# A change to a kernel

A Trainium2 kernel in Tile. Each change is traced through the code before it is run; then its result is given, and at the end why.

## The inputs

From the reference program:

~~~python
D_MODEL = 1024
BATCH = 1
SEQ = 256
DEPTH = 2
N_HEADS_A = 8
HEAD_DIM_A = 64
KV_LATENT = 256
IDX_HEADS = 8
IDX_DIM = 64
TOPK_MAX = 256
Q_BLOCK = 128
SSM_D_INNER = 1024
SSM_HEADS = 16
SSM_HEAD_DIM = SSM_D_INNER // SSM_HEADS
SSM_GROUPS = 2
SSM_STATE = 128
SSM_CONV = 4
SSM_CHUNK = 128
SC_WIDTH = D_MODEL
SC_CONV = 3
D_FF = -(-8 * D_MODEL // (3 * 256)) * 256
EPS = 1e-6
A_SIZES = (N_HEADS_A * HEAD_DIM_A, KV_LATENT, IDX_HEADS * IDX_DIM, IDX_DIM, IDX_HEADS)
B_SIZES = (SSM_D_INNER, SSM_D_INNER + 2 * SSM_GROUPS * SSM_STATE, SSM_HEADS)
D_IN_EVEN = sum(A_SIZES) + sum(B_SIZES)
D_OUT_EVEN = N_HEADS_A * HEAD_DIM_A + SSM_D_INNER
DEPTH_2 = 1
HEAD_DIM = 64
FOX_HEADS = 8
SWA_HEADS = 8
SWA_KV_HEADS = 2
SWA_GROUP = SWA_HEADS // SWA_KV_HEADS
WINDOW = 128
ROPE_THETA = 10000.0
N_GROUPS = 8
EXPERTS_PER_GROUP = 8
N_EXPERTS = N_GROUPS * EXPERTS_PER_GROUP
TOP_K = 2
D_EXPERT = D_MODEL // 2
MOE_BLOCK = 128
FOX_W = FOX_HEADS * HEAD_DIM
N_IN = sum(IN_SPLITS)
def setup_inputs(seed=0):
    out = dict(first_inputs(seed))
    for name, value in second_inputs(seed + 1).items():
        if name != "x":
            out[name + "_2"] = value
    return out
def setup_inputs(seed=0):
    import zlib
    import numpy as np
    out = dict(_drawn_inputs(seed))
    spreads = {}
    factors = {'l0_kv_norm': 5.283,
     'l1_ffn_norm': 3.944,
     'b_gate_2': 8.0,
     'attn_sinks_2': 5.156,
     'b_group_2': 8.0,
     'b_expert_2': 7.894,
     'l0_conv_b': 2.671,
     'l0_ssm_norm': 3.369}
    for name, (base, spread) in spreads.items():
        noise = np.random.default_rng([zlib.crc32(name.encode()), seed]).standard_normal(out[name].shape)
        drawn = base * np.exp(spread * noise) if base else spread * noise
        out[name] = __import__('jax').numpy.asarray(drawn.astype(out[name].dtype))
    for name, factor in factors.items():
        out[name] = (out[name] * factor).astype(out[name].dtype)
    return out
~~~

## The kernel

This version passes the check below. Parts that the changes do not touch are left out, as marked.

~~~python
from contextlib import ExitStack
import itertools
import numpy as np
import concourse.bass as bass
import concourse.tile as tile
from concourse import mybir
F32 = mybir.dt.float32
F32R = mybir.dt.float32r
BF16 = mybir.dt.bfloat16
I32 = mybir.dt.int32
AF = mybir.ActivationFunctionType
ALU = mybir.AluOpType
AX = mybir.AxisListType
PSUM = bass.MemoryType.PSUM
P = 128
T = 256
D = 1024
# ... lines 18 to 25 left out
NE = 64
# ... lines 27 to 35 left out
DBANK = "wk"
NLAST = 3
MAGIC = 1.5 * 2.0 ** 23
TWO_PI = (6.28125, 0.0019350051879882812, 2 * np.pi - 6.28125 - 0.0019350051879882812)
KEPT_COLS = [
    ("ident", 128), ("iota4", 128), ("rev", 8), ("g_ffn2", 8), ("g_moe", 8), ("g_fin2", 8), ("brout", 72),
# ... lines 42 to 53 left out
    at, o = {}, 0
    for n, w in cols:
        at[n] = (o, w)
# ... lines 57 to 66 left out
class Turn:
    units = HALVES
    def __init__(self, net, gain, head=None):
        self.net, self.gain = net, gain
# ... lines 71 to 73 left out
        self.ss = net.sm.tile([P, 2], F32, tag="ss", name="ss")
    def part(self, b, cols):
        net, nc = self.net, self.net.nc
        k0, k1 = (c // P for c in cols)
        ps = net.flip(b, range(k0, k1))
# ... lines 79 to 81 left out
        nc.scalar.activation(self.xh[:, ks, dst], xg, AF.Copy)
# ... lines 83 to 85 left out
    def done(self, b):
        self.net.square(self.ss, b)
    def rstd(self):
        return self.net.rstd_of(self.net.sm, self.ss, 2, D, "rstd")
class FinalTurn(Turn):
    def __init__(self, net):
        super().__init__(net, net.gain2)
        self.ss2 = net.sm.tile([P, 2], F32, tag="ss", name="ss2")
    def done(self, b):
        super().done(b)
        x = self.net.x[:, b]
        self.net.nc.vector.tensor_tensor(x, x, self.net.fn, op=ALU.mult)
        self.net.square(self.ss2, b)
class Routing:
# ... lines 100 to 102 left out
    def __init__(self, net):
        self.net, mp = net, net.moe
# ... lines 105 to 107 left out
        net.keys = mp.tile([P, 2, 2], F32, name="keys")
        self.rstd = mp.tile([P, 2], F32, name="rstd3")
        self.ss = mp.tile([P, 2], F32, name="ss3")
        self.lg = mp.tile([P, 2, 72], F32, name="lg")
        self.xT = [mp.tile([P, KT, P], F32, tag="xe", name="xT3", bufs=2) for _ in range(2)]
        self.ps, self.rest = {}, {}
    def part(self, b, cols):
        net, nc = self.net, self.net.nc
        k0, k1 = (c // P for c in cols)
        ps = net.flip(b, range(k0, k1))
# ... lines 118 to 121 left out
    def use(self, b, cols):
        net, nc = self.net, self.net.nc
        if not cols[0]:
            self.ps[b] = net.wk()
        for k in range(cols[0] // P, cols[1] // P):
            self.last = nc.tensor.matmul(self.ps[b][:, :72], self.xT[b][:, k], self.wr[:, k],
# ... lines 128 to 131 left out
    def done(self, b):
        net, nc = self.net, self.net.nc
        net.square(self.ss, b)
        rstd = net.rstd_of(net.moe, self.ss[:, b:b + 1], 1, D, self.rstd[:, b:b + 1])
# ... lines 136 to 141 left out
    def rows(self, b, cols):
        net, nc = self.net, self.net.nc
        c0, c1 = cols
        x = net.x[:, b, c0:c1].rearrange("p (q j) -> p j q", j=8)
        if b:
            rest = self.xT[0][:, c0 // P:c1 // P].rearrange("p k t -> p (k t)")
# ... lines 148 to 150 left out
        g = net.xg[b][0][:, :, c0 // 8:c1 // 8]
        nc.scalar.activation(g, x, AF.Copy)
        nc.vector.tensor_tensor(rest, x, g, op=ALU.subtract)
    def rows2(self, b, cols):
        nc, rest = self.net.nc, self.rest[b, cols]
        g = [t[:, :, cols[0] // 8:cols[1] // 8] for t in self.net.xg[b]]
        nc.scalar.activation(g[1], rest, AF.Copy)
        nc.vector.tensor_tensor(g[2], rest, g[1], op=ALU.subtract)
class Net:
# ... lines 160 to 166 left out
    def c(self, name, a=0, b=None):
        cst, (o, w) = next((t, at[name]) for t, at in ((self.kept, KO), (self.cst, DO), (self.cst0, LO)) if name in at)
        return cst[:, o + a:o + (w if b is None else b)]
# ... lines 170 to 172 left out
    def chunk(self, src, n=1024):
# ... lines 174 to 179 left out
        nc.sync.dma_start(raw[:, :n], src)
        hi = self.parts.tile([P, 1024], F32R, tag="whi", name="whi")
        lo = self.parts.tile([P, 1024], F32R, tag="wlo", name="wlo")
        nc.scalar.activation(hi[:, :n], raw[:, :n], AF.Copy)
# ... lines 184 to 187 left out
        mm(ps, sh, mh, start=start, stop=False, **kw)
        mm(ps, sh, ml, start=False, stop=False, **kw)
        mm(ps, sl, mh, start=False, stop=stop, **kw)
    def acc(self):
        return self.psA.tile([P, 512], F32, tag="acc", name="acc")
    def wk(self):
        return self.psB.tile([P, 512], F32, tag="wk", name="wk")
    def btype(self, srcs, xh, xl, first=None, ps=None):
        ps = self.acc() if ps is None else ps
# ... lines 197 to 222 left out
    def row_of(self, cols, dst):
        n = len(cols)
        ps = self.wk()
        for i, col in enumerate(cols):
            self.nc.tensor.matmul(ps[:, i * P:(i + 1) * P], col.to_broadcast([P, P]), self.c("ident"),
                                  start=True, stop=True)
        self.nc.scalar.copy(dst, ps[:, :n * P])
    def out_chunk(self, src, accs, yh, yl, kt, first):
        hi, lo = self.chunk(src)
# ... lines 232 to 236 left out
    def residual(self, accs, b, cols, scale=None):
        nc, (c0, c1) = self.nc, cols
        xs, acc = self.x[:, b, c0:c1], accs[b][c0 // 512][:, c0 % 512:c0 % 512 + c1 - c0]
        if scale is None:
            nc.vector.tensor_tensor(xs, acc, xs, op=ALU.add)
        else:
            nc.vector.scalar_tensor_tensor(xs, acc, scale[:, b:b + 1], xs, op0=ALU.mult, op1=ALU.add)
    def out_last(self, srcs, ys, accs, first, turn, scale=None, loaded=None):
        parts = [self.chunk(src) for src in srcs]
# ... lines 246 to 248 left out
        for b in range(2):
            for cols in units[b]:
                half, n, sl = cols[0] // 512, 0, slice(*cols)
                for (hi, lo), (yh, yl, kt) in zip(parts, ys):
                    self.mm3(accs[b][half][:, cols[0] - 512 * half:cols[1] - 512 * half],
                             yh[:, kt, b * P:b * P + P], yl[:, kt, b * P:b * P + P],
                             hi[:, sl], lo[:, sl], first and n == 0, n == len(ys) - 1,
                             skip_group_check=cols[0] % 512 > 0)
                    n += 1
                if not b:
                    self.residual(accs, b, cols, scale)
# ... lines 260 to 266 left out
        for cols in units[1]:
            with self.tc.high_priority(offset=HURRY):
                self.residual(accs, 1, cols, scale)
# ... lines 270 to 275 left out
    def square(self, ss, b):
        junk = self.xt.tile([P, D], BF16, tag="xg", name="junk", bufs=2)
        self.nc.scalar.activation(junk, self.x[:, b], AF.Square, accum_out=ss[:, b:b + 1])
    def flip(self, b, ks):
        ps = self.wk()
        for i, k in enumerate(ks):
            self.nc.tensor.transpose(ps[:, i * P:i * P + P], self.x[:, b, k * P:k * P + P], self.c("ident"))
# ... lines 283 to 289 left out
        nc.vector.tensor_tensor(rest, ps, b[0], op=ALU.subtract)
# ... lines 291 to 300 left out
    def head_pairs(self, q4):
        return [([4 * q4 + par, 4 * q4 + 2 + par], slice(par * 64, par * 64 + 64),
                 self.wk().rearrange("p (h s) -> p h s", h=2)) for par in range(2)]
    def attend(self, pool, b, qT, kT, v, vcol, mask, oh, ol, bias=None, sinks=None):
# ... lines 305 to 307 left out
        def scores(q4):
            pairs = self.head_pairs(q4)
            for _, _, ps in pairs:
                nc.tensor.matmul(ps[:, :, :ns], self.negI, mask[:, None, :ns].to_broadcast([P, 2, ns]),
                                 start=True, stop=False)
            if bias is not None:
                for hs, _, ps in pairs:
# ... lines 315 to 321 left out
        def softmax(hs, rows, ps):
# ... lines 323 to 329 left out
            for j in range(2):
                nc.scalar.activation(pt[:, j, :ns], ps[:, j, :ns], AF.Exp, bias=mx[:, 1, j:j + 1], scale=0.125,
                                     accum_out=mx[:, 2, j:j + 1])
# ... lines 333 to 340 left out
        def values(pairs):
            pTs = []
            for hs, rows, pt in pairs:
                tp = self.wk()
                for j in range(2):
                    for s in range(nb):
                        i = j * nb + s
                        nc.tensor.transpose(tp[:, i * P:i * P + P], pt[:, j, s * P:s * P + P], self.c("ident"))
# ... lines 349 to 351 left out
            for j in range(2):
                for s in range(nb):
                    for (hs, rows, _), pT in zip(pairs, pTs):
# ... lines 355 to 358 left out
        oT = self.wk()
# ... lines 360 to 363 left out
        nc.scalar.activation(oh[:, :4, dst], o3, AF.Copy)
        nc.vector.tensor_tensor(ol[:, :4, dst], o3, oh[:, :4, dst].bitcast(F32), op=ALU.subtract)
    def begin(self, ctx, dense):
# ... lines 367 to 374 left out
        self.sm = dense.enter_context(tc.tile_pool(name="small", bufs=2))
# ... lines 376 to 380 left out
    def load_consts(self, op):
# ... lines 382 to 386 left out
        nc.vector.tensor_scalar(self.negI, self.c("ident"), -BIG, None, op0=ALU.mult)
# ... lines 388 to 390 left out
        for n, _ in KEPT16:
# ... lines 392 to 394 left out
    def layer0(self, turn):
        tc, nc, d = self.tc, self.nc, self.d
        with ExitStack() as ctx:
# ... lines 398 to 405 left out
            nc.scalar.activation(warm, self.mhalf, AF.Copy)
            idle = op.tile([P, 256], BF16, name="idle")
            nc.vector.memset(idle, 0.0)
            self.busy(idle, NWARM, idle[:, :P])
            g0 = []
            for q in range(4):
# ... lines 412 to 416 left out
                for k in range(2 * q, 2 * q + 2):
                    g, src = ga[:, k:k + 1], xr[:, (k % 4) * T:(k % 4) * T + T]
                    nc.scalar.activation(xh[:, k], src, AF.Copy, scale=g)
                    nc.vector.scalar_tensor_tensor(xl[:, k], src, g, xh[:, k].bitcast(F32),
# ... lines 421 to 426 left out
            ss = self.sm.tile([P, 2], F32, tag="ss", name="ss")
            self.square(ss, 0)
            junk = self.xt.tile([P, D], BF16, tag="xg", name="junk", bufs=2)
            nc.vector.scalar_tensor_tensor(junk, self.x[:, 1], 1.0, self.x[:, 1], op0=ALU.mult, op1=ALU.mult,
                                           accum_out=ss[:, 1:2])
            rstd = self.rstd_of(self.sm, ss, 2, D, "rstd")
# ... lines 433 to 446 left out
            with tc.tile_pool(name="dsa", bufs=1) as dp:
# ... lines 448 to 463 left out
                for b in range(2):
                    r = rstd[:, b:b + 1]
                    nc.scalar.activation(ckv[:, b], accs[b][:, :256], AF.Copy, scale=r)
# ... lines 467 to 470 left out
                    junk = self.xt.tile([P, D], BF16, tag="xg", name="junk", bufs=2)
                    nc.scalar.activation(junk[:, :256], ckv[:, b], AF.Square, accum_out=ssk[:, b:b + 1])
# ... lines 473 to 475 left out
                ps = self.wk()
                for b in range(2):
                    nc.vector.tensor_scalar(ckv[:, b], ckv[:, b], rk[:, b:b + 1], None, op0=ALU.mult)
                for c in range(2):
                    for b in range(2):
                        nc.tensor.transpose(ps[:, c * T + b * P:c * T + b * P + P], ckv[:, b, c * P:c * P + P],
                                            self.c("ident"))
# ... lines 483 to 486 left out
                wkv = [self.ring.tile([P, 1024], F32, tag="raw", name="wukv") for _ in range(2)]
# ... lines 488 to 492 left out
                for h2 in range(2):
                    ps = self.wk()
# ... lines 495 to 500 left out
                for b in range(2):
                    ps = self.wk()
# ... lines 503 to 517 left out
                for b in range(2):
# ... lines 519 to 522 left out
                    for q4 in range(2):
# ... lines 524 to 528 left out
                        for hs, _, ps in pairs:
# ... lines 530 to 538 left out
                for _ in range(TOPK // 8):
# ... lines 540 to 555 left out
    def steps(self, op, dtr, dt, a, eb):
# ... lines 557 to 565 left out
        ps = self.wk()
# ... lines 567 to 573 left out
        ps = self.wk()
# ... lines 575 to 580 left out
    def mamba_in(self, xh, xl, rb2, xs, zs, bc, cb, eb):
        nc, d, cv = self.nc, self.d, self.cv
        above4 = self.m_above[:, None, :].to_broadcast([P, 4, P])
        def conv(i):
# ... lines 585 to 590 left out
            for m in range(2):
                ct = {4: 8, 5: 10}.get(i, (i - 6) * 2) + m
                w = [self.c("convw", ct * 4 + j, ct * 4 + j + 1) for j in range(4)]
                nc.scalar.activation(ca[:, m], xp[:, m, 0:T], AF.Copy, scale=w[0])
# ... lines 595 to 598 left out
        def cbt(g):
            ps = self.acc() if DBANK == "acc" else self.wk()
# ... lines 601 to 609 left out
        def decays(q):
            for i, (l, eo, masked) in enumerate(((0, 0, True), (1, 2, False), (1, 1, True))):
                ps = self.acc() if q < 2 and DBANK == "acc" else self.wk()
# ... lines 613 to 625 left out
    def mamba(self, ctx, xs, zs, cb, dt, decays, yah, yal, turn):
        tc, nc, d, cv = self.tc, self.nc, self.d, self.cv
        mp = ctx.enter_context(tc.tile_pool(name="mam", bufs=1))
# ... lines 629 to 631 left out
        for g in range(2):
            for b in range(2):
                ps = self.wk()
                for i in range(4):
                    nc.tensor.transpose(ps[:, i * P:i * P + P], xs[:, g * 4 + i, b * P:b * P + P], self.c("ident"))
# ... lines 637 to 642 left out
        ss = mp.tile([P, 4], F32, name="ssg")
        def scan(q):
# ... lines 645 to 658 left out
            nc.scalar.activation(sq, y, AF.Square)
            for i in range(2):
                ct = 2 * q + i
                g = self.c("ssmn", ct, ct + 1)
                nc.scalar.activation(yh[:, ct], y[:, i], AF.Copy, scale=g)
# ... lines 664 to 666 left out
        def group(g):
            sq = [scan(2 * g), scan(2 * g + 1)]
            ps = self.wk()
# ... lines 670 to 673 left out
            nc.scalar.copy(ss[:, 2 * g:2 * g + 2], ps[:, :2])
            return self.rstd_of(mp, ss[:, 2 * g:2 * g + 2], 2, 512, f"rg{g}")
        def project(c0, uh, ul, k0, scale, turn=None):
            accs = [[self.acc(), self.acc()] for _ in range(2)]
            turn = turn and turn()
            self.out_last([d["l0_out"][2 * c0 + c] for c in range(4)], [(uh, ul, k0 + c) for c in range(4)], accs,
                          True, turn, scale)
# ... lines 681 to 688 left out
    def log1p_exp_neg_abs(self, pool, out, x, t):
# ... lines 690 to 692 left out
        nc.scalar.activation(e, t, AF.Exp, scale=-1.0)
# ... lines 694 to 708 left out
    def ffn_head(self, w):
        def head(turn):
            turn.parts = [self.chunk(self.d[w + "_gu"][c]) for c in range(4)]
            turn.ps0 = self.wk()
# ... lines 713 to 715 left out
    def ffn(self, turn, w, nxt):
        tc, nc, d = self.tc, self.nc, self.d
        with tc.tile_pool(name="ffn", bufs=2) as fp:
            rstd = turn.rstd()
            accs = [[self.acc(), self.acc()] for _ in range(2)]
            ps = [turn.ps0, self.wk()]
# ... lines 722 to 725 left out
            for b in range(2):
                s = fp.tile([P, 2, T], F32, tag="s", name="s")
                nc.scalar.activation(s[:, 0], ps[b][:, :256], AF.Silu, scale=rstd[:, b:b + 1])
                nc.vector.tensor_tensor(h[:, b], ps[b][:, 256:], s[:, 0], op=ALU.mult)
            def split(h):
                hh = fp.tile([P, 2, T], F32R, tag="hh", name="hh")
                hl = fp.tile([P, 2, T], F32R, tag="hl", name="hl")
                nc.scalar.activation(hh, h, AF.Copy)
                nc.vector.tensor_tensor(hl, h, hh.bitcast(F32), op=ALU.subtract)
                return hh, hl
            def flip(h):
                ps = self.wk()
                for m in range(2):
                    for b in range(2):
                        nc.tensor.transpose(ps[:, m * T + b * P:m * T + b * P + P], h[:, b, m * P:m * P + P],
                                            self.c("ident"))
                return split(ps.rearrange("p (m t) -> p m t", m=2))
            def up(i):
                src = d[w + "_gu_b"]
                s = fp.tile([P, 2, T], F32, tag="s", name="s")
                h = fp.tile([P, 2, T], F32, tag="h", name="h")
                self.btype2(s, src[4 * i:4 * i + 2], turn.xx, self.wk)
                nc.vector.tensor_tensor(s, s, rb2, op=ALU.mult)
                nc.scalar.activation(s, s, AF.Silu)
                self.btype2(h, src[4 * i + 2:4 * i + 4], turn.xx, self.wk)
# ... lines 751 to 754 left out
            else:
                self.fn = fp.tile([P, D], F32, name="fn", bufs=1)
                nc.sync.dma_start(self.fn, d["final_norm"].partition_broadcast(P))
# ... lines 758 to 765 left out
            last = step(new)
            ys = [(hh, hl, 0), (hh, hl, 1), (*last, 0), (*last, 1)]
# ... lines 768 to 770 left out
    def layer1(self, turn, nxt):
        tc, nc, d = self.tc, self.nc, self.d
        with tc.tile_pool(name="l1", bufs=2) as lp:
# ... lines 774 to 780 left out
            for i in range(4):
# ... lines 782 to 789 left out
                for m in range(2):
                    ct = 2 * i + m
                    w = [self.c("c1w", ct * 3 + j, ct * 3 + j + 1) for j in range(3)]
                    nc.scalar.activation(cv[:, m], u[:, m, 0:T], AF.Copy, scale=w[0])
# ... lines 794 to 800 left out
                nc.scalar.activation(yh[:, 2 * i:2 * i + 2], y, AF.Copy)
                nc.vector.tensor_tensor(yl[:, 2 * i:2 * i + 2], y, yh[:, 2 * i:2 * i + 2].bitcast(F32),
                                        op=ALU.subtract)
            accs = [[self.acc(), self.acc()] for _ in range(2)]
# ... lines 805 to 809 left out
    def angles(self, pool):
# ... lines 811 to 815 left out
        cs = self.cpool.tile([P, 2, 2, 32], F32, name="cs")
# ... lines 817 to 826 left out
        nc.vector.tensor_scalar(cs[:, 1], ang, lim, -lim, op0=ALU.min, op1=ALU.max)
        nc.vector.tensor_scalar(n, ang, np.pi / 2, -2 * np.pi, op0=ALU.is_gt, op1=ALU.mult)
        nc.vector.scalar_tensor_tensor(ang, ang, np.pi / 2, n, op0=ALU.add, op1=ALU.add)
        nc.vector.tensor_scalar(cs[:, 0], ang, lim, -lim, op0=ALU.min, op1=ALU.max)
        nc.scalar.activation(cs, cs, AF.Sin)
        self.cs = cs
# ... lines 833 to 842 left out
    def mixer(self, turn):
        tc, nc, d = self.tc, self.nc, self.d
        gates_pool = tc.tile_pool(name="b2", bufs=1)
        with gates_pool as gp:
# ... lines 847 to 849 left out
            with tc.tile_pool(name="att2", bufs=1) as ap:
                xh, xl = turn.xh, turn.xl
                r1, ss = turn.rstd(), turn.ss2
                rr = self.sm.tile([P, 2], F32, tag="rr", name="rr")
                nc.vector.tensor_tensor(rr, r1, r1, op=ALU.mult)
                nc.vector.tensor_tensor(ss, ss, rr, op=ALU.mult)
                r2 = self.rstd_of(self.sm, ss, 2, D, "r2")
# ... lines 857 to 863 left out
                for b in range(2):
# ... lines 865 to 867 left out
                    nc.scalar.activation(qk[:, b, 512:], ps[b][:, 8:136], AF.Copy, scale=r)
                    nc.scalar.activation(vs[:, b], ps[b][:, 136:264], AF.Copy, scale=r)
# ... lines 870 to 877 left out
                ps = self.wk()
# ... lines 879 to 887 left out
                for b in range(2):
                    nc.scalar.activation(qk[:, b, :512], ps[b], AF.Copy, scale=rr[:, b:b + 1])
# ... lines 890 to 893 left out
                    co, si = (self.cs[:, i, b, None, :].to_broadcast([P, 10, 32]) for i in range(2))
# ... lines 895 to 900 left out
                    tp = self.wk()
                    for i in range(4):
                        nc.tensor.transpose(tp[:, i * P:i * P + P], ro[:, i * P:i * P + P], self.c("ident"))
                    nc.scalar.copy(qsT[:, :, b * P:b * P + P], tp.rearrange("p (a t) -> p a t", a=4))
                    tp = self.wk()
                    for i in range(2):
                        for par in range(2):
                            nc.tensor.matmul(tp[par * 64:par * 64 + 64, i * P:i * P + P],
                                             ro[:, 512 + i * 64:576 + i * 64], self.c("ident"), start=True, stop=True)
# ... lines 910 to 921 left out
                for b in range(2):
                    nc.scalar.activation(vf[:, b], ps[b], AF.Copy, scale=rr[:, b:b + 1])
# ... lines 924 to 929 left out
            for b in range(2):
                nc.scalar.activation(self.x[:, b], self.x[:, b], AF.Copy, scale=r1[:, b:b + 1])
# ... lines 932 to 946 left out
            for i in range(2):
                for s in range(2):
                    if i == 0 and s == 1:
                        self.slot(NMID - 1, mid[NMID - 1])
                    for j in range(2):
                        hi, lo = self.chunk(d["b2_proj"][4 * s + 2 * i + j])
                        h3, l3 = (t.rearrange("p (k n) -> p k n", k=4) for t in (hi, lo))
                        ps = self.wk()
                        for m in range(2):
                            c0 = m * P
                            for k in range(4):
                                self.mm3(ps[:, m * T:m * T + T], h3[:, k, c0:c0 + P], l3[:, k, c0:c0 + P],
# ... lines 959 to 961 left out
                for j in range(2):
# ... lines 963 to 965 left out
                    nc.scalar.activation(mh[:, sl], g, AF.Copy)
                    nc.vector.tensor_tensor(ml[:, sl], g, mh[:, sl].bitcast(F32), op=ALU.subtract)
        accs = [[self.acc(), self.acc()] for _ in range(2)]
# ... lines 969 to 972 left out
        last = range(8 - NLAST, 8)
        self.out_last([d["b2_out"][c] for c in last], [(mh, ml, c) for c in last], accs, False, turn,
# ... lines 975 to 977 left out
    def slot(self, i, t=None):
# ... lines 979 to 981 left out
        e, w = divmod(i, 3)
        parts = 4 if i == 3 * NE - 1 else 1
        n = 4096 // parts
        for c in range(parts):
            self.nc.sync.dma_start(t[:, c * n:c * n + n], self.d["wx"][e, w, :, c * n:c * n + n])
        self.pieces[i] = t
    def open_moe(self):
        self.moe = self.outer.enter_context(self.tc.tile_pool(name="moe", bufs=1, side="right", reuse_waits="tile"))
        self.wr = self.moe.tile([P, KT, 72], F32, name="wr")
        self.nc.sync.dma_start(self.wr, self.d["w_rout"])
    def late_slots(self):
        self.open_slots("mid2", range(NMID, NRING))
        self.slot(NRING, self.ringslot)
        self.rows0 = self.outer.enter_context(
            self.tc.tile_pool(name="rows0", bufs=1, side="right", reuse_waits="tile"))
# ... lines 997 to 1003 left out
        tiles = {}
# ... lines 1005 to 1015 left out
    def route(self, rp, lg):
# ... lines 1017 to 1032 left out
        self.busy(self.x[:, 0, :256], 2, top.rearrange("p b j -> p (b j)"))
# ... lines 1034 to 1039 left out
        eb = rp.tile([P, 2, NE], BF16, name="eb")
# ... lines 1041 to 1044 left out
        rk = rp.tile([P, 2, NE], F32, name="rk")
        ps = self.wk()
        nc.tensor.matmul(ps[:, :NE], self.c16("stri"), eb[:, 0], start=True, stop=True)
        nc.tensor.matmul(ps[:, NE:2 * NE], self.c16("ones"), eb[:, 0], start=True, stop=False)
        self.ranked = nc.tensor.matmul(ps[:, NE:2 * NE], self.c16("stri"), eb[:, 1], start=False, stop=True)
        nc.vector.scalar_tensor_tensor(rk, ps[:, :2 * NE].rearrange("p (b e) -> p b e", b=2), 1.0, eb,
# ... lines 1051 to 1054 left out
    def gates(self, rp):
# ... lines 1056 to 1061 left out
        for b in range(2):
            nc.scalar.activation(eg[:, b], lg[:, b, :8], AF.Exp, bias=ng[:, b:b + 1], accum_out=sg[:, b:b + 1])
# ... lines 1064 to 1084 left out
        es = [rp.tile([P, 2, NE], F32, name=f"e{i}") for i in range(2)]
# ... lines 1086 to 1088 left out
        gt = rp.tile([P, 2, NE], F32, name="gt")
# ... lines 1090 to 1095 left out
        ps = self.wk()
        for b in range(2):
            nc.tensor.matmul(ps[:NE, 0:1], eb[:, b], self.c16("ones", 0, 1), start=b == 0, stop=b == 1)
        thr = rp.tile([NE, 7], F32, name="thr")
        more = rp.tile([NE, 1], F32, name="more")
        more16 = rp.tile([NE, 1], BF16, name="more16")
        nc.vector.tensor_scalar(thr, self.c("iota4", 0, 7)[:NE], 32.0, None, op0=ALU.mult)
        nc.vector.tensor_scalar(thr, thr, ps[:NE, 0:1], 0.0, op0=ALU.is_lt, op1=ALU.add, accum_out=more)
        nc.vector.tensor_copy(more16, more)
        ps = self.wk()
        mb = more16.to_broadcast([NE, P])
        nc.tensor.matmul(ps[:, :NE], mb, self.c16("stri")[:NE, :NE], start=True, stop=True)
        nc.tensor.matmul(ps[:, NE:2 * NE], mb, self.c16("tri")[:NE, :NE], start=True, stop=True)
        self.ends = rp.tile([P, NE], F32, name="ends")
        nc.vector.tensor_copy(self.ends, ps[:, NE:2 * NE])
        key = rp.tile([P, 2, NE], F32, name="key")
        kv = rp.tile([P, 2, NE], F32, name="kv")
        nc.vector.scalar_tensor_tensor(key, ps[:, None, :NE].to_broadcast([P, 2, NE]), 32.0, self.rk,
# ... lines 1114 to 1120 left out
        nc.vector.tensor_copy(self.nmore, self.ends[0:1, NE - 1:NE])
    def gather(self, dest, sel, n):
        nc = self.nc
        per = 512 // n
        for j0 in range(0, 8, per):
            ps = self.wk()
# ... lines 1127 to 1136 left out
        self.rs3 = pool.tile([P, 2, 3], BF16, name="rs3")
        rest = pool.tile([P, 2], F32, name="rs_rest")
        nc.vector.tensor_copy(self.rs3[:, :, 0], rstd)
        nc.vector.tensor_tensor(rest, rstd, self.rs3[:, :, 0], op=ALU.subtract)
        nc.vector.tensor_copy(self.rs3[:, :, 1], rest)
        nc.vector.tensor_tensor(self.rs3[:, :, 2], rest, self.rs3[:, :, 1], op=ALU.subtract)
    def factors(self, sel, n):
        nc = self.nc
        ps = self.wk()
        for e in range(n):
            for b in range(2):
                for c in range(4):
                    nc.tensor.matmul(ps[32 * c:32 * c + 32, 3 * e:3 * e + 3], sel[:, b, 32 * e:32 * e + 32],
                                     self.rs3[:, b], start=b == 0, stop=b == 1, tile_position=(0, 32 * c))
        rs = self.moe2.tile([P, 4], F32, tag="rs", name="rs", bufs=3)[:, :n]
        nc.vector.tensor_reduce(rs, ps[:, :3 * n].rearrange("p (e i) -> p e i", i=3), axis=AX.X, op=ALU.add)
        return rs
    def activate(self, pool, ps, rs):
        nc = self.nc
        a = pool.tile([P, 256], F32, tag="a", name="a", bufs=2)
        nc.scalar.activation(a, ps[:, :256], AF.Copy, scale=rs)
        pt = self.wk()
        for hf in range(2):
            nc.tensor.transpose(pt[:, hf * P:hf * P + P], a[:, hf * P:hf * P + P], self.c("ident"))
        p5 = pt[:, :256].rearrange("p (f g n) -> p f g n", f=2, g=2)
        sl = pool.tile([P, 2, 64], F32, tag="sl", name="sl", bufs=2)
        nc.scalar.activation(sl, p5[:, :, 0], AF.Silu)
        h = pool.tile([P, 2, 64], F32, tag="h", name="h", bufs=2)
        nc.vector.tensor_tensor(h, p5[:, :, 1], sl, op=ALU.mult)
        return h
    def spread(self, pool, dg):
        nc = self.nc
        ps = self.wk()
        for b in range(2):
            nc.tensor.transpose(ps[:, b * P:b * P + P], dg[:, b], self.c("ident"))
# ... lines 1172 to 1184 stand in the diff
        sel = self.moe2.tile([P, 2, P], BF16, tag="sel", name="sel", bufs=2)[:, :, :32 * n]
        i32 = self.c("iota4", 0, 32)
        for b in range(2):
            self.nc.vector.tensor_tensor(sel[:, b].rearrange("p (e s) -> p e s", e=n),
                                         i32[:, None, :].to_broadcast([P, n, 32]),
                                         self.rk[:, b, e:e + n, None].to_broadcast([P, n, 32]), op=ALU.is_equal)
        return sel
    def experts(self):
        tc, nc, d = self.tc, self.nc, self.d
        mp = self.moe2
        rs, h1 = {}, {}
        def gather(e, n, xe):
            sel = self.sel(e, n)
            self.gather(xe, sel, 32 * n)
            f = self.factors(sel, n)
            rs.update({e + i: f[:, i:i + 1] for i in range(n)})
        def up(e):
            h1[e] = ps = self.wk()
            w13 = [self.pieces.pop(3 * e + w) for w in range(2)]
            for j in range(8):
                for c in range(4):
                    o = (c // 2) * 2048 + (j % 4) * 512 + (c % 2) * 256
                    nc.tensor.matmul(ps[32 * c:32 * c + 32, :256], xe[:, j, e % 4 * 32:e % 4 * 32 + 32],
                                     w13[j // 4][:, o:o + 256], start=j == 0, stop=j == 7,
                                     tile_position=(0, 32 * c))
        for e in range(NE):
            last = e == NE - 1
            if e % 4 == 0:
                xe = self.moe.tile([P, 8, P], F32, tag="xe", name="xe", bufs=2)
                if e:
                    gather(e, 4, xe)
                else:
                    gather(0, 1, xe[:, :, :32])
            if e not in h1:
                up(e)
            if e == 0:
                gather(1, 3, xe[:, :, 32:])
                self.gates(self.rt)
            w2 = self.pieces.pop(3 * e + 2)
            dg = mp.tile([P, 2, P], F32, tag="dg", name="dg", bufs=2)
            for b in range(2):
                nc.vector.tensor_scalar(dg[:, b], self.c("iota4"), self.rk[:, b, e:e + 1], self.gt[:, b, e:e + 1],
                                        op0=ALU.is_equal, op1=ALU.mult)
            h = self.activate(mp, h1[e], rs[e])
            if e == 0:
                up(1)
            if e == NE - 2:
                self.busy(h.rearrange("p f n -> p (f n)"), 8)
            if last:
                self.finish(mp, h, w2, dg, fn)
                break
            ps = self.wk()
            for k in range(4):
                for c in range(4):
                    self.down(ps, h, w2, k, c)
            y = mp.tile([P, 256], F32, tag="y", name="y", bufs=2)
            nc.vector.tensor_copy(y, ps[:, :256])
            dT = self.spread(mp, dg)
            self.combine(y, dT, busy=e == NE - 2)
            for i2 in range(3 * e, 3 * e + 3):
                if i2 + NSLOT < 3 * NE:
                    self.slot(i2 + NSLOT)
            if e == NE // 2 - 1:
                self.further(mp)
            if e == NE - 3:
                s = (3 * NE - NSLOT) % NSLOT
                fn = self.slots[s].tile([P, 4096], F32, tag=f"w{s}", name="fn2")[:, :D]
                for half in range(2):
                    g = self.c("g_fin2", 4 * half, 4 * half + 4)
                    self.row_of([g[:, k:k + 1] for k in range(4)], fn[:, half * 512:half * 512 + 512])
    def busy(self, rhs, n, lhs=None):
        lhs = self.c("ident") if lhs is None else lhs
        ps = self.wk()[:lhs.shape[-1], :rhs.shape[-1]]
# ... lines 1258 to 1264 stand in the diff
        tc, nc, d = self.tc, self.nc, self.d
        ci = mp.tile([P, 1], F32, name="ci")
        nc.vector.memset(ci, 0.0)
        n = nc.values_load(self.nmore[0:1, 0:1], min_val=0, max_val=16,
                           skip_runtime_bounds_check_because="512 assignments hold at most 15 rounds past the first")
        with tc.If(n > 0), tc.For_i(0, n, 1):
            ne = mp.tile([1, NE], F32, name="ne")
            ef = mp.tile([1, 1], F32, name="ef")
            ei = mp.tile([1, 1], I32, name="ei")
            nc.vector.tensor_scalar(ne, self.ends[0:1], ci[0:1], 0.0, op0=ALU.is_le, op1=ALU.add, accum_out=ef)
            nc.vector.tensor_copy(ei, ef)
            r = nc.sync.value_load(ei[0:1, 0:1], min_val=0, max_val=NE - 1)
            io = mp.tile([P, P], F32, name="io")
            c32 = mp.tile([P, 1], F32, name="c32")
            nc.vector.tensor_scalar(c32, ci, 32.0, None, op0=ALU.mult)
            nc.vector.tensor_scalar(io, self.c("iota4"), c32, None, op0=ALU.add)
            nc.vector.tensor_scalar(ci, ci, 1.0, None, op0=ALU.add)
            sel = mp.tile([P, 2, 32], BF16, name="msel")
            dg = mp.tile([P, 2, P], F32, tag="dg", name="mdg", bufs=2)
            tt = mp.tile([P, P], F32, name="mtt")
            for b in range(2):
                k1, k2 = (self.keys[:, i, b:b + 1] for i in range(2))
                nc.vector.tensor_scalar(sel[:, b], io[:, :32], k1, None, op0=ALU.is_equal)
                nc.vector.scalar_tensor_tensor(sel[:, b], io[:, :32], k2, sel[:, b], op0=ALU.is_equal, op1=ALU.add)
                nc.vector.tensor_scalar(dg[:, b], io, k1, self.pr[:, 0, b:b + 1], op0=ALU.is_equal, op1=ALU.mult)
                nc.vector.tensor_scalar(tt, io, k2, self.pr[:, 1, b:b + 1], op0=ALU.is_equal, op1=ALU.mult)
                nc.vector.tensor_tensor(dg[:, b], dg[:, b], tt, op=ALU.add)
            xe = mp.tile([P, 8, 32], F32, name="mxe")
            self.gather(xe, sel, 32)
            rs = self.factors(sel, 1)
            ps = self.wk()
            for j in range(8):
                for i in range(2):
                    w = mp.tile([P, 512], F32, tag="mw", name="mw")
                    src = d["wx"][bass.ds(r, 1), j // 4].rearrange("e p n -> p (e n)")
                    o = i * 2048 + j % 4 * 512
                    nc.sync.dma_start(w, src[:, o:o + 512])
                    for c in (2 * i, 2 * i + 1):
                        nc.tensor.matmul(ps[32 * c:32 * c + 32, :256], xe[:, j], w[:, c % 2 * 256:c % 2 * 256 + 256],
                                         start=j == 0, stop=j == 7, tile_position=(0, 32 * c))
# ... lines 1305 to 1314 stand in the diff
                                         w[:, c % 2 * 256:c % 2 * 256 + 256], start=k == 0, stop=k == 3,
                                         tile_position=(0, 32 * c))
            y = mp.tile([P, 256], F32, tag="y", name="y", bufs=2)
            nc.vector.tensor_copy(y, ps[:, :256])
# ... lines 1319 to 1367 stand in the diff
        net.outer = ctx
        with ExitStack() as dense:
            net.begin(ctx, dense)
            net.xt = dense.enter_context(tc.tile_pool(name="xt", bufs=1))
            with ExitStack() as bufs2:
                net.xt = bufs2.enter_context(tc.tile_pool(name="xt", bufs=1))
                with ExitStack() as accs:
                    net.psA = accs.enter_context(tc.tile_pool(name="psA", bufs=4, space=PSUM))
                    with ExitStack() as bufs:
                        net.ring = bufs.enter_context(tc.tile_pool(name="ring", bufs=6))
                        net.parts = bufs.enter_context(tc.tile_pool(name="parts", bufs=6))
                        turn = net.layer0(lambda: Turn(net, net.c("g_ffn0"), net.ffn_head("l0")))
                        net.dump("x1", net.x)
                        turn = net.ffn(turn, "l0", lambda: Turn(net, net.c("g_c1")))
                        net.dump("x1f", net.x)
                        turn = net.layer1(turn, lambda: Turn(net, net.c("g_ffn1"), net.ffn_head("l1")))
                        net.dump("x1c", net.x)
                        turn = net.ffn(turn, "l1", lambda: FinalTurn(net))
                    net.pieces, net.slots = {}, {}
                    net.parts = bufs2.enter_context(tc.tile_pool(name="parts2", bufs=3, reuse_waits="tile"))
                    net.open_slots("early", range(NEARLY))
                    net.ringslot = net.open_slots("ringslot", [NRING], False)[NRING]
# ... lines 1390 to 1396 stand in the diff
            net.row_tiles(net.rt, 1, range(1, 3))
            with tc.issue_after(net.routed.ins):
                for cols in rt.units[1]:
                    rt.rows2(1, cols)
# ... lines 1401 to 1408 stand in the diff
        net.experts()
def b_tiles(w):
    n = w.shape[1] // P
    return np.ascontiguousarray(w.reshape(KT, P, n, P).transpose(2, 1, 0, 3).reshape(n, P, 1024))
def a_tiles(w, m=512):
    n = w.shape[1] // m
    return np.ascontiguousarray(w.reshape(4, 2, P, n, m).transpose(3, 0, 2, 1, 4).reshape(4 * n, P, 2 * m))
def o_tiles(w):
    return np.ascontiguousarray(w.reshape(-1, P, 1024))
def kcols(g):
    return g.reshape(-1, P).T
def rep(v):
    return np.broadcast_to(v.reshape(1, -1), (P, v.size))
def layouts(i):
    f = np.float32
    d = {}
    d["x"] = np.ascontiguousarray(i["x"].reshape(2, P, D).transpose(1, 0, 2))
    d["xT"] = np.ascontiguousarray(i["x"].reshape(T, KT, P).transpose(2, 1, 0).reshape(P, KT * T))
    r = np.arange(P)
    k, l = r[:, None], r[None, :]
    half = np.arange(32, dtype=f)
    z = np.zeros((P, P), f)
    cst = {
        "ident": np.eye(P, dtype=f), "tri": (k <= l).astype(f), "stri": (k < l).astype(f),
        "ones": np.ones((P, P), f),
        "noncausal": np.concatenate([z, (l > k).astype(f)], 1),
        "above": (l < k).astype(f),
        "swaprev": np.concatenate([(l <= k).astype(f), (l > k).astype(f)], 1),
        "rev": rep(np.arange(8, 0, -1, dtype=f)), "iota4": rep(np.tile(np.arange(1, 33, dtype=f), 4)),
        "g_fin2": kcols(i["final_norm_2"]), "invf": rep(f(10000.0) ** (-half * f(2.0) / f(64))),
        "kvn": kcols(i["l0_kv_norm"]),
        "convw": i["l0_conv_w"].reshape(4, 12, P).transpose(2, 1, 0).reshape(P, 48),
        "convb": kcols(i["l0_conv_b"]), "ssmn": kcols(i["l0_ssm_norm"]),
        "dch": kcols(np.repeat(i["l0_D"], 64)),
        "g_ffn0": kcols(i["l0_ffn_norm"]), "g_c1": kcols(i["l1_conv_norm"]),
        "c1w": i["l1_conv_w"].reshape(3, 8, P).transpose(2, 1, 0).reshape(P, 24),
        "g_ffn1": kcols(i["l1_ffn_norm"]), "g_attn2": kcols(i["attn_norm_2"][0]),
        "g_final": kcols(i["final_norm"]), "bgate": kcols(i["b_gate_2"][0].reshape(-1)),
        "g_ffn2": kcols(i["ffn_norm_2"][0]), "g_moe": i["ffn_norm_2"][0].reshape(P, 8),
# ... lines 1448 to 1453 left out
    for name, cols in (("kept", KEPT_COLS), ("cst", DENSE_COLS), ("cst0", L0_COLS)):
        d[name] = np.ascontiguousarray(np.concatenate([cst[n].reshape(P, w) for n, w in cols], 1), dtype=f)
    d["g_attn0"] = np.ascontiguousarray(kcols(i["l0_attn_norm"]))
    w = i["l0_in_w"]
    q, ckv, iq, ik, iw, zz, xx, bm, dt = np.split(w, np.cumsum([512, 256, 512, 64, 8, 1024, 1024, 512]), 1)
    g0 = np.concatenate([ckv, iw, dt, ik, ik], 1)
    d["l0_g0"] = a_tiles(g0, NG0)
    d["l0_b"] = np.concatenate([b_tiles(t) for t in (iq, q, bm, xx, zz)], 0)
    d["w_ukv"] = np.ascontiguousarray(np.stack(
        [i["l0_w_uk"].transpose(2, 0, 1).reshape(2, P, 512), i["l0_w_uv"].transpose(1, 0, 2).reshape(2, P, 512)]
    ).transpose(2, 0, 1, 3).reshape(P, 2048))
    d["l0_out"] = o_tiles(i["l0_out_w"])
    for n in ("l0", "l1"):
        gu = np.concatenate([i[n + "_w_gate"].reshape(D, NSTEP, 256), i[n + "_w_up"].reshape(D, NSTEP, 256)], 2)
        d[n + "_gu"], d[n + "_gu_b"] = a_tiles(gu[:, 0]), b_tiles(gu[:, 1:].reshape(D, -1))
        d[n + "_down"] = o_tiles(i[n + "_w_down"])
    d["l1_in"] = b_tiles(i["l1_in_w"])
    d["l1_out"] = o_tiles(i["l1_out_w"])
    d["final_norm"] = i["final_norm"]
    d["pos"] = np.ascontiguousarray(i["positions_2"].reshape(2, P).T)
    qf, kf, vf, fl, qs, ks, vs, gl = np.split(i["w_in_2"][0], np.cumsum([512, 512, 512, 8, 512, 128, 128]), 1)
    fks = np.concatenate([fl, ks, vs], 1)
    d["b2_fks"] = a_tiles(fks, 264)
    d["b2_qs"], d["b2_v"] = a_tiles(qs), a_tiles(vf)
    d["b2_qk"] = np.concatenate([b_tiles(qf), b_tiles(kf)], 0)
    d["b2_gl"] = b_tiles(gl)
    d["b2_proj"] = np.concatenate(
        [np.ascontiguousarray(i[n][0].reshape(4, P, 4, 256).transpose(2, 1, 0, 3).reshape(4, P, 1024))
         for n in ("w_proj_fox_2", "w_proj_swa_2")], 0)
    d["b2_out"] = o_tiles(i["w_out_2"][0])
    wr = np.concatenate([i["w_group_2"][0], i["w_expert_2"][0]], 1)
    d["w_rout"] = np.ascontiguousarray(wr.reshape(KT, P, 72).transpose(1, 0, 2))
    wx = d["wx"] = np.empty((NE, 3, P, 4096), f)
    for w in range(2):
# ... lines 1488 to 1494 stand in the diff
    from concourse.bass_utils import run_bass_kernel_spmd
    arrays = layouts({n: np.asarray(a) for n, a in inputs.items()})
    nc = bacc.Bacc("TRN2", target_bir_lowering=False, num_devices=1, dynamic_dma_scratch_size=1024)
    d = {n: nc.dram_tensor(f"in_{n}", a.shape, mybir.dt.from_np(a.dtype), kind="ExternalInput").ap()
         for n, a in arrays.items()}
    out = nc.dram_tensor("out_y", (T, D), F32, kind="ExternalOutput").ap()
    with tile.TileContext(nc) as tc:
        build(tc, d, out)
    r = run_bass_kernel_spmd(nc, [{f"in_{n}": np.ascontiguousarray(a) for n, a in arrays.items()}], core_ids=[0])
    return r.results[0]["out_y"].reshape(1, T, D)
~~~

## The check

Each version is built for the chip and then run in the instruction-level simulator with its race detector on. The run must end, and the outputs must be finite and agree with the reference within bounds. A version can fail by a data race, a semaphore race, a deadlock, NaN or inf, wrong values, a read of memory that it has not written, or a refusal by the build. The simulator fills memory that was never written with NaN and refuses most reads of bytes that still belong to an earlier tile. Tile gives a tile its slot at its first write; tiles of one tag take their slots in the order in which the code first writes them, while other ready work may be reordered; a deadlock over slots is found when the kernel is built. The race detector takes semaphore waits and drains, with what follows from them, as order. Queue order serves between TensorE's matmuls and transposes, except in the row-tile case below; on another engine it does not order a compute instruction's write after an earlier compute instruction's read, whatever the distance. It also counts as data races, when nothing orders them, two engines on one PSUM bank and 32-partition quadrant, reads included; two matmuls from different row tiles of one tiling mode into one bank and quadrant; and two Pool instructions in which different Q7 cores both read or both write the same 16 partitions, the cores being counted from each operand's start partition. A wait on an engine's compute instruction covers its earlier compute instructions. Most reads of SBUF or PSUM bytes last written under another tensor's name are refused, padding included.

## Change 1, to the kernel above

~~~diff
--- before.py
+++ after.py
@@ -1172,13 +1172,14 @@
         dT = pool.tile([P, T], F32, tag="dT", name="dT", bufs=2)
         nc.scalar.copy(dT, ps[:, :T])
         return dT
-    def combine(self, y, dT, cs=range(4), last=False, busy=0):
-        nc = self.nc
-        for b in range(2):
-            for c in cs:
+    def combine(self, y, dT, last=False, busy=0):
+        nc = self.nc
+        for i in range(2):
+            for c in range(4):
+                b = (c // 2 + i) % 2
                 r = slice(32 * c, 32 * c + 32)
-                nc.tensor.matmul(self.res[c][:, b * 256:b * 256 + 256], dT[r, b * P:b * P + P], y[r], start=False,
-                                 stop=last and b == 1, tile_position=(32 * c, 0), skip_group_check=True)
+                nc.tensor.matmul(self.res[b][c % 2][:, c // 2], dT[r, b * P:b * P + P], y[r], start=False,
+                                 stop=last and i == 1, tile_position=(32 * c, 0), skip_group_check=True)
                 if busy and c % 2:
                     self.busy(y, busy)
     def sel(self, e, n):
@@ -1258,7 +1259,7 @@
         for _ in range(n):
             self.nc.tensor.matmul(ps, lhs, rhs, start=True, stop=True)
     def down(self, ps, h, w2, k, c):
-        o = c * 1024 + k * 256
+        o = k * 1024 + c * 256
         self.nc.tensor.matmul(ps[32 * c:32 * c + 32, :256], h[:, k % 2, (k // 2) * 32:(k // 2) * 32 + 32],
                               w2[:, o:o + 256], start=k == 0, stop=k == 3, tile_position=(0, 32 * c))
     def further(self, mp):
@@ -1305,10 +1306,11 @@
             h = self.activate(mp, ps, rs)
             ps = self.wk()
             for k in range(4):
-                src = d["wx"][bass.ds(r, 1), 2].rearrange("e p (c k n) -> p (e c) k n", c=4, k=4)
+                src = d["wx"][bass.ds(r, 1), 2].rearrange("e p n -> p (e n)")
                 for i in range(2):
                     w = mp.tile([P, 512], F32, tag="mw", name="mw")
-                    nc.sync.dma_start(w.rearrange("p (c n) -> p c n", c=2), src[:, 2 * i:2 * i + 2, k])
+                    o = k * 1024 + i * 512
+                    nc.sync.dma_start(w, src[:, o:o + 512])
                     for c in (2 * i, 2 * i + 1):
                         nc.tensor.matmul(ps[32 * c:32 * c + 32, :256],
                                          h[:, k % 2, (k // 2) * 32:(k // 2) * 32 + 32],
@@ -1319,49 +1321,37 @@
             self.combine(y, self.spread(mp, dg))
     def finish(self, mp, h, w2, dg, fn):
         nc = self.nc
-        fn = fn.rearrange("p (c n) -> p c n", c=4)
+        ss = mp.tile([P, 2, 2], F32, name="ssf")
+        s2 = mp.tile([P, 2], F32, name="s2f")
         os = [self.moe.tile([P, 4, 256], F32, tag="xe", name="o", bufs=2) for _ in range(2)]
-        ss = mp.tile([P, 2, 4], F32, name="ssf")
-        s2 = mp.tile([P, 2], F32, name="s2f")
+        ov, fv = ([t.rearrange("p (h q) n -> p q h n", q=2) for t in ts]
+                  for ts in (os, [fn.rearrange("p (c n) -> p c n", c=4)]))
+        dT = self.spread(mp, dg)
+        ps = self.wk()
+        for k in range(4):
+            for c in range(4):
+                self.down(ps, h, w2, k, c)
         y = mp.tile([P, 256], F32, tag="y", name="y", bufs=2)
-        dT = self.spread(mp, dg)
-        res = [[self.res[c][:, b * 256:b * 256 + 256] for b in range(2)] for c in range(4)]
-        def down(c0, c1):
-            ps = self.wk()
-            for k in range(4):
-                for c in range(c0, c1):
-                    self.down(ps, h, w2, k, c)
-            nc.vector.tensor_copy(y[32 * c0:32 * c1], ps[32 * c0:32 * c1, :256])
-        def add(c0, c1):
-            self.combine(y, dT, range(c0, c1), True)
-            for c in range(c0, c1):
-                for b in range(2):
-                    junk = mp.tile([P, 256], BF16, tag="junkf", name="junkf", bufs=2)
-                    nc.scalar.activation(junk, res[c][b], AF.Square, accum_out=ss[:, b, c:c + 1])
-                if c < 3:
-                    for b in range(2):
-                        nc.vector.tensor_tensor(os[b][:, c], res[c][b], fn[:, c], op=ALU.mult)
-        down(0, 3)
-        down(3, 4)
-        add(0, 3)
-        add(3, 4)
+        nc.vector.tensor_copy(y, ps[:, :256])
+        self.combine(y, dT, True)
+        banks = [(b, q) for q in range(2) for b in range(2)]
+        for i in range(4):
+            b, q = banks[i]
+            junk = mp.tile([P, 512], BF16, tag="junkf", name="junkf")
+            nc.scalar.activation(junk, self.res[b][q].rearrange("p h n -> p (h n)"), AF.Square,
+                                 accum_out=ss[:, b, q:q + 1])
+            b, q = banks[(i + 2) % 4]
+            nc.vector.tensor_tensor(ov[b][:, q], self.res[b][q], fv[0][:, q], op=ALU.mult)
         nc.vector.tensor_reduce(s2, ss, axis=AX.X, op=ALU.add)
         r = self.rstd_of(mp, s2, 2, D, "rf")
-        def scale(b, c0, c1):
-            o = os[b][:, c0:c1]
-            if b:
-                nc.scalar.activation(o, o, AF.Copy, scale=r[:, 1:2])
-            else:
-                nc.vector.tensor_scalar(o, o, r[:, 0:1], None, op0=ALU.mult)
-        for c0 in (0, 2):
+        for c in (0, 2):
             for b in range(2):
-                if c0:
-                    scale(b, 2, 3)
-                    nc.vector.scalar_tensor_tensor(os[b][:, 3], res[3][b], r[:, b:b + 1], fn[:, 3],
-                                                   op0=ALU.mult, op1=ALU.mult)
+                o = os[b][:, c:c + 2].rearrange("p c n -> p (c n)")
+                if b:
+                    nc.scalar.activation(o, o, AF.Copy, scale=r[:, 1:2])
                 else:
-                    scale(b, 0, 2)
-                nc.sync.dma_start(self.out[b * P:b * P + P, 256 * c0:256 * c0 + 512], os[b][:, c0:c0 + 2].rearrange("p c n -> p (c n)"))
+                    nc.vector.tensor_scalar(o, o, r[:, 0:1], None, op0=ALU.mult)
+                (nc.scalar if b else nc.sync).dma_start(self.out[b * P:b * P + P, 256 * c:256 * c + 512], o)
 def build(tc, d, out, dbg=None):
     net = Net(tc, d, out, dbg)
     with ExitStack() as ctx:
@@ -1390,7 +1380,7 @@
                     net.turns = itertools.cycle(range(4))
                     rt = net.mixer(turn)
                 psR = ctx.enter_context(tc.tile_pool(name="psR", bufs=1, space=PSUM))
-                net.res = [psR.tile([P, 512], F32, name=f"res{c}") for c in range(4)]
+                net.res = [[psR.tile([P, 2, 256], F32, name=f"res{b}{q}") for q in range(2)] for b in range(2)]
             net.open_slots("late1", range(NMID2, NLATE1))
             net.rt = ctx.enter_context(tc.tile_pool(name="rt", bufs=1, side="right", reuse_waits="tile"))
             net.route(net.rt, rt.lg)
@@ -1401,8 +1391,9 @@
                 net.split_rstd(net.rt, rt.rstd)
             for c in range(4):
                 with tc.issue_after(net.ranked.ins if c == 3 else rt.last.ins):
-                    tc.nc.tensor.matmul(net.res[c].rearrange("p (b n) -> p b n", b=2), net.c("ident"),
-                                        net.x[:, :, 256 * c:256 * c + 256], start=True, stop=False,
+                    b, q = divmod(c, 2)
+                    xb = net.x[:, b].rearrange("p (h q n) -> p q h n", h=2, q=2)
+                    tc.nc.tensor.matmul(net.res[b][q], net.c("ident"), xb[:, q], start=True, stop=False,
                                         skip_group_check=True)
         net.open_slots("late", range(NLATE1, NSLOT))
         net.moe2 = ctx.enter_context(tc.tile_pool(name="moe2", bufs=1, side="right", reuse_waits="tile"))
@@ -1488,7 +1479,7 @@
         for k, n in enumerate(("w1_2", "w3_2")):
             rows = i[n][0].reshape(NE, P, 8, 512)[:, :, 4 * w:4 * w + 4]
             wx[:, w, :, 2048 * k:2048 * k + 2048] = rows.reshape(NE, P, 2048)
-    wx[:, 2] = i["w2_2"][0].reshape(NE, 4, P, 4, 256).transpose(0, 2, 3, 1, 4).reshape(NE, P, 4096)
+    wx[:, 2] = i["w2_2"][0].reshape(NE, 4, P, 1024).transpose(0, 2, 1, 3).reshape(NE, P, 4096)
     return d
 def kernel(**inputs):
     import concourse.bacc as bacc
~~~

### Trace

1. The diff, hunk by hunk.
- `combine`: `cs` is dropped. The loop is now `i` outer and `c` inner with `b = (c // 2 + i) % 2`. The output is `self.res[b][c % 2][:, c // 2]` with `tile_position=(32 * c, 0)`. It touches the four psR banks.
- `down`: the weight offset becomes `k * 1024 + c * 256`.
- `further`: the w2 load into tag `mw` becomes a flat slice at `k * 1024 + i * 512`.
- `finish`: one `down` pass into one `wk` tile, one copy into `y`, one `combine`, then Square and multiply per bank. `ss` is [P, 2, 2] and `junkf` is [P, 512] without `bufs=2`. Stores go out on `nc.scalar` and `nc.sync`.
- `build`: `net.res` becomes a 2×2 list of [P, 2, 256] PSUM tiles, and the seed matmul reads `xb[:, q]`.
- `layouts`: `wx[:, 2]` is ordered (k, n) per partition.

2. Does the w2 layout match its readers? `reshape(NE, 4, P, 1024).transpose(0, 2, 1, 3)` puts w2 row `k*128 + p`, column n, at offset `k*1024 + n` of partition p. In `down`, k=0, c=0 gives 0; k=1, c=2 gives 1536, which is row block 1, columns 512..767; k=3, c=3 gives 3840..4095. The old layout gave the same element at `c*1024 + k*256`. In `further`, k=3, i=1 gives o=3584..4095, columns 512..1023, and c=2, 3 read `w[:, 0:256]` and `w[:, 256:512]`. Both readers agree with the layout and stay within 4096.

3. Does the seed match the new bank meaning? `"p (h q n) -> p q h n"` with h=2, q=2, n=256 maps column `h*512 + q*256 + n`. So `res[b][q][:, h]` holds column chunk 2h+q of token block b. `combine` writes chunk c to `res[b][c % 2][:, c // 2]`, that is q = c%2, h = c//2, chunk 2h+q = c. The indices agree. Each tile is 2×256×4 = 2048 bytes, one bank, four banks as before. Each seed has `start=True` and writes all 512 columns on 128 partitions, so every written-bit is set before the `start=False` matmuls add. The moving operand is an SBUF view with 512 elements, within one bank.

4. Which row tile writes which bank in `combine`? The row tile is the start partition of the stationary operand `dT[r]`, 32c, which `tile_position=(32 * c, 0)` must match; each output covers all 128 partitions, so all four quadrants.
- i=0: c=0 (row 0) writes `res[0][0][:, 0]`; c=1 (row 32) writes `res[0][1][:, 0]`; c=2 (row 64) has b=1 and writes `res[1][0][:, 1]`; c=3 (row 96) writes `res[1][1][:, 1]`.
- i=1: c=0 (row 0) has b=1 and writes `res[1][0][:, 0]`; c=1 (row 32) writes `res[1][1][:, 0]`; c=2 (row 64) has b=0 and writes `res[0][0][:, 1]`; c=3 (row 96) writes `res[0][1][:, 1]`.
All eight (b, c) pairs are covered once. Before the change bank `res[c]` was written only by row tile 32c. Now `res[0][0]` and `res[1][0]` each take rows 0 and 64, and `res[0][1]` and `res[1][1]` each take rows 32 and 96.

5. Are the two row tiles on one bank ordered? Take `res[1][0]`: the third matmul (row 64, columns 256..511) and the fifth (row 0, columns 0..255), with only the fourth between them. Both have K=32 and 128 output partitions, so they belong to one tiling mode. The Trainium skill, page "PSUM — Partial Sum Buffer", states that different row tiles cannot use the same bank at the same time, that software must synchronise them, and that a different address in the same bank and quadrant still collides. The swap of b only spreads each group of four over four banks; it inserts no wait between the groups. Tile gives two TensorE instructions queue order only, and the check rejects queue order across row tiles.

6. Could another wait supply the order? Both matmuls read `dT` and `y`, which ScalarE and VectorE wrote before the first matmul of the call. Any wait on those producers is met at the first matmul and says nothing about the completion of the third. For e=0, `busy=e == NE - 2` is False, so nothing stands between the eight matmuls. No other engine reads `res` until `finish`, so no round trip through a semaphore orders them. The Trainium skill, page "TensorE: Matmul & The Clock Gate", states that matmuls of distinct row groups run concurrently, starting about 4 ns apart; with 256 columns each lasts over 100 ns, so the third and fifth overlap. The pair is unordered: a PSUM bank conflict at the first `combine`, for expert 0. The pairs fourth/sixth on `res[1][1]`, first/seventh on `res[0][0]` and second/eighth on `res[0][1]` repeat it.

7. `finish`, matmul part. `down` writes `ps[32 * c:32 * c + 32, :256]` with `tile_position=(0, 32 * c)`: column tiles on separate quadrants, which the same PSUM page allows in one bank. k=0 carries `start` per quadrant. `y` is fully written by `tensor_copy(y, ps[:, :256])` before `combine` reads it. `spread` takes and evacuates its `wk` tile before `ps` is taken, so the two do not block each other.

8. `finish`, readers of `res`. `banks` = [(0,0), (1,0), (0,1), (1,1)]. At i=0 ScalarE squares (0,0) while VectorE multiplies (0,1); at i=1 it is (1,0) against (1,1); at i=2 ScalarE reaches (0,1) and VectorE (0,0). Each bank is read by both engines, and Tile serialises same-bank pairs of two engines within one tile. The waits run ScalarE i=2 after VectorE i=0 and VectorE i=2 after ScalarE i=0, which forms no cycle. All four `ss[:, b, q]` entries are written before the reduce.

9. Views and operands. `"p (h q) n -> p q h n"` gives `ov[b][:, q][:, h]` = `os[b][:, 2h+q]` and the same for `fv[0]`, matching step 3. The multiply has one PSUM input and one SBUF input, both [P, 2, 256]. All four chunks of each `os[b]` are written before scaling. `junkf` is 1024 bytes per partition; earlier it was 2×512 bytes, so space is unchanged. Its single slot chains the four Squares on ScalarE through Tile's release waits.

10. Stores. c=0 and c=2 write columns 0..511 and 512..1023 for rows `b*P..b*P+127`: four disjoint regions. A plain fp32 DMA from the ScalarE queue is legal, and Tile orders it after the scaling of `o`.

11. Weighing. Layout, seeding, indices and `finish` close, so the arithmetic is right if the matmuls do not collide. The one fault is in steps 5 and 6: matmuls from row tiles 64 and 0 write bank `res[1][0]` with queue order alone. It arises on every schedule, at expert 0, long before `finish`. The forecast is that the detector reports a PSUM bank conflict in `combine`; a pass would need a TensorE-to-TensorE wait that no printed line asks for.

Verdict before the run: it fails with a data race (chance of passing: 10 in 100).

### Result

The version failed with a data race.

~~~text
PsumBankConflict: PSUM bank conflict (core 0): PE WRITE(res10_8197) and the earlier PE WRITE(res10_8197) both use PSUM bank 6, partitions 0-31, and nothing orders them: the earlier instruction is PE instruction #5150 and engine PE is only synchronized with PE instructions through #5145. PSUM collision: two Tensor Engine matmuls from different row tiles (stationary operands at SBUF partitions 64 and 0, tiling mode 32x128) write the same PSUM bank quadrant (partitions 0-127 and 0-127) without ordering. The PE array runs different row tiles of one tiling mode concurrently; on trn2 this is NRT error 1004 (PSUM_COLLISION) at 4 or more fp32 columns per matmul and silently wrong sums at 1-2 columns.
Prior Instruction I-8584 :  PE Matmult out=[dt.float32@res10_8197_set+256:[[512, 128], [1, 256]]] in=[dt.float32@y_8575_set+16384:[[256, 32], [1, 256]], dt.float32@dT_8580_set+16512:[[256, 32], [1, 128]]] start_tensor_calc=False stop_tensor_calc=False tile_size=(32, 128) tile_position=(64, 0) 
Current Instruction I-8586 :  PE Matmult out=[dt.float32@res10_8197_set:[[512, 128], [1, 256]]] in=[dt.float32@y_8575_set:[[256, 32], [1, 256]], dt.float32@dT_8580_set+128:[[256, 32], [1, 128]]] start_tensor_calc=False stop_tensor_calc=False tile_size=(32, 128) tile_position=(0, 0) 
~~~

## Trying a fix

Steps 4 to 6 already found this: I-8584 is the row-64 write to `res[1][0][:, 1]` (`res10_8197`, offset 256), I-8586 the row-0 write to `[:, 0]`. PE #5150 lies beyond the ordered #5145. Eight pairs on four banks need one bank per chunk c; `finish` must index accordingly.

~~~diff
--- before.py
+++ after.py
@@ -1175,10 +1175,9 @@
     def combine(self, y, dT, last=False, busy=0):
         nc = self.nc
-        for i in range(2):
+        for b in range(2):
             for c in range(4):
-                b = (c // 2 + i) % 2
                 r = slice(32 * c, 32 * c + 32)
-                nc.tensor.matmul(self.res[b][c % 2][:, c // 2], dT[r, b * P:b * P + P], y[r], start=False,
-                                 stop=last and i == 1, tile_position=(32 * c, 0), skip_group_check=True)
+                nc.tensor.matmul(self.res[c][:, b], dT[r, b * P:b * P + P], y[r], start=False,
+                                 stop=last and b == 1, tile_position=(32 * c, 0), skip_group_check=True)
                 if busy and c % 2:
                     self.busy(y, busy)
@@ -1322,9 +1321,8 @@
     def finish(self, mp, h, w2, dg, fn):
         nc = self.nc
-        ss = mp.tile([P, 2, 2], F32, name="ssf")
+        fn = fn.rearrange("p (c n) -> p c n", c=4)
+        ss = mp.tile([P, 2, 4], F32, name="ssf")
         s2 = mp.tile([P, 2], F32, name="s2f")
         os = [self.moe.tile([P, 4, 256], F32, tag="xe", name="o", bufs=2) for _ in range(2)]
-        ov, fv = ([t.rearrange("p (h q) n -> p q h n", q=2) for t in ts]
-                  for ts in (os, [fn.rearrange("p (c n) -> p c n", c=4)]))
         dT = self.spread(mp, dg)
         ps = self.wk()
@@ -1335,12 +1333,11 @@
         nc.vector.tensor_copy(y, ps[:, :256])
         self.combine(y, dT, True)
-        banks = [(b, q) for q in range(2) for b in range(2)]
         for i in range(4):
-            b, q = banks[i]
-            junk = mp.tile([P, 512], BF16, tag="junkf", name="junkf")
-            nc.scalar.activation(junk, self.res[b][q].rearrange("p h n -> p (h n)"), AF.Square,
-                                 accum_out=ss[:, b, q:q + 1])
-            b, q = banks[(i + 2) % 4]
-            nc.vector.tensor_tensor(ov[b][:, q], self.res[b][q], fv[0][:, q], op=ALU.mult)
+            c = (i + 2) % 4
+            for b in range(2):
+                junk = mp.tile([P, 256], BF16, tag="junkf", name="junkf", bufs=2)
+                nc.scalar.activation(junk, self.res[i][:, b], AF.Square, accum_out=ss[:, b, i:i + 1])
+            for b in range(2):
+                nc.vector.tensor_tensor(os[b][:, c], self.res[c][:, b], fn[:, c], op=ALU.mult)
         nc.vector.tensor_reduce(s2, ss, axis=AX.X, op=ALU.add)
         r = self.rstd_of(mp, s2, 2, D, "rf")
@@ -1381,5 +1378,5 @@
                     rt = net.mixer(turn)
                 psR = ctx.enter_context(tc.tile_pool(name="psR", bufs=1, space=PSUM))
-                net.res = [[psR.tile([P, 2, 256], F32, name=f"res{b}{q}") for q in range(2)] for b in range(2)]
+                net.res = [psR.tile([P, 2, 256], F32, name=f"res{c}") for c in range(4)]
             net.open_slots("late1", range(NMID2, NLATE1))
             net.rt = ctx.enter_context(tc.tile_pool(name="rt", bufs=1, side="right", reuse_waits="tile"))
@@ -1392,7 +1389,6 @@
             for c in range(4):
                 with tc.issue_after(net.ranked.ins if c == 3 else rt.last.ins):
-                    b, q = divmod(c, 2)
-                    xb = net.x[:, b].rearrange("p (h q n) -> p q h n", h=2, q=2)
-                    tc.nc.tensor.matmul(net.res[b][q], net.c("ident"), xb[:, q], start=True, stop=False,
+                    tc.nc.tensor.matmul(net.res[c], net.c("ident"),
+                                        net.x[:, :, 256 * c:256 * c + 256], start=True, stop=False,
                                         skip_group_check=True)
         net.open_slots("late", range(NLATE1, NSLOT))
~~~

Row tile 32c alone now writes bank `res[c]`, so queue order serves within each bank. The seed, the halves and all eight `ss` entries agree on chunk c and block b. The four banks remain, and two 512-byte `junkf` slots equal the former single one. The flat w2 layout, the single pass in `finish`, the staggered bank readers and the ScalarE store remain. Their first full run is the remaining risk, chiefly an ordering fault near the end, but a pass is likely. Chance of passing: 90 in 100.

The patched version passed the check.

The run confirms that one bank per chunk c cures the conflict. The mapping is the same where `further` calls `combine`, but no printed line shows that the run entered that loop. The patched version was not run on a chip. "Row tile 32c alone now writes bank `res[c]`" holds for `combine` only: the full-height seed matmul writes it too. Given up are the banks per token block, their swapped order and the 512-column Squares and multiplies. The kept hunks passed together; no run tested one alone.

## Why change 1 failed

The rule that decides the case is in the Trainium skill, page "PSUM — Partial Sum Buffer": matmuls from different row tiles of one tiling mode may not write one bank and quadrant unsynchronised. Before the change each `res[c]` received `combine` writes from row tile 32c alone, where queue order serves.

A chip would be harmed too: that page measured status 1004 at 4 or more fp32 columns, and these matmuls write 256.

The trace in hindsight. Steps 4 and 5 decided it, and both hold. The result settles the doubt left in step 11: Tile placed no TensorE wait between the pair. The message does not name the expert, so step 6's expert 0 is likely, not confirmed. The overlap in time in step 6 was estimated from page figures and was not measured. The other three pairs of step 6 are the same fault, went unreported, and are absent from the patched version. The 512-column reads and the views of steps 8 and 9 were not run to an output; the patched version replaces them.

To carry over. When a change remaps which PSUM tile a row-tiled matmul writes, list for each bank the `tile_position` rows that reach it. Two rows of one tiling mode on one bank and quadrant conflict unless a wait or a drain orders them, even with disjoint columns and another matmul in between.
